# Reordering of the FFN's activation sums, their deferred quadrant difference, and issue-order edges around the first up-projection factors

A Trainium2 kernel in Tile, reviewed for correctness before it was run.

## The reference

~~~python
import math
import jax, jax.numpy as jnp
from jax import lax
import numpy as np
D_MODEL = 2048
BATCH = 1
SEQ = 512
DEPTH = 1
CHUNK = 64
LEFT_CHUNKS = 8
BAND = LEFT_CHUNKS + 1
MIX_WIDTH = D_MODEL
ATTN_WIDTH = MIX_WIDTH // 2
POOL_WIDTH = MIX_WIDTH - ATTN_WIDTH
HEAD_DIM = 128
N_HEADS = ATTN_WIDTH // HEAD_DIM
REL_CLIP = 128
POOL_WINDOWS = (2, 4, 8, 16)
N_POOL_GROUPS = len(POOL_WINDOWS)
POOL_GROUP = POOL_WIDTH // N_POOL_GROUPS
IN_WIDTH = 3 * ATTN_WIDTH + POOL_WIDTH
D_FF = 5632
CONV_WIDTH = 3
NORM_EPS = 1e-6
kernel_name = "hybrid_chunked_attn_multiscale_pool_convffn"
def rms_norm(x, g):
    xf = x.astype(jnp.float32)
    y = xf * lax.rsqrt(jnp.mean(xf * xf, axis=-1, keepdims=True) + NORM_EPS)
    return (y * g.astype(jnp.float32)).astype(x.dtype)
def _band_bias_index():
    q_pos = np.arange(CHUNK) + LEFT_CHUNKS * CHUNK
    k_pos = np.arange(BAND * CHUNK)
    rel = np.clip(q_pos[:, None] - k_pos[None, :], -REL_CLIP, REL_CLIP)
    return (rel + REL_CLIP).astype(np.int32)
def chunked_attention(q, k, v, rel_bias):
    B, S, H, Dh = q.shape
    N = S // CHUNK
    qc = q.reshape(B, N, CHUNK, H, Dh)
    pad = ((0, 0), (LEFT_CHUNKS * CHUNK, 0), (0, 0), (0, 0))
    kc = jnp.pad(k, pad).reshape(B, N + LEFT_CHUNKS, CHUNK, H, Dh)
    vc = jnp.pad(v, pad).reshape(B, N + LEFT_CHUNKS, CHUNK, H, Dh)
    scale = 1.0 / math.sqrt(Dh)
    scores = jnp.concatenate(
        [jnp.einsum('bnqhd,bnkhd->bnhqk', qc, kc[:, j:j + N],
                    preferred_element_type=jnp.float32) for j in range(BAND)],
        axis=-1) * scale
    bias = rel_bias.astype(jnp.float32)[:, _band_bias_index()]
    scores = scores + bias[None, None]
    key_chunk = np.repeat(np.arange(BAND), CHUNK)
    valid = (jnp.arange(N)[:, None] + key_chunk[None, :]) >= LEFT_CHUNKS
    scores = jnp.where(valid[None, :, None, None, :], scores, jnp.float32(-1e30))
    probs = jax.nn.softmax(scores, axis=-1).astype(v.dtype)
    out = 0.0
    for j in range(BAND):
        out = out + jnp.einsum('bnhqk,bnkhd->bnqhd',
                               probs[..., j * CHUNK:(j + 1) * CHUNK], vc[:, j:j + N])
    return out.reshape(B, S, H, Dh)
def multiscale_pool(u, pool_w, pool_scale):
    B, S, _ = u.shape
    uf = u.astype(jnp.float32)
    cs = jnp.cumsum(uf, axis=1)
    pos_count = jnp.arange(1, S + 1, dtype=jnp.float32)
    groups = []
    for g, w in enumerate(POOL_WINDOWS):
        sl = slice(g * POOL_GROUP, (g + 1) * POOL_GROUP)
        csg = cs[..., sl]
        shifted = jnp.pad(csg, ((0, 0), (w, 0), (0, 0)))[:, :S]
        count = jnp.minimum(pos_count, jnp.float32(w))[None, :, None]
        groups.append((csg - shifted) / count - uf[..., sl])
    pooled = jnp.stack(groups, axis=2).astype(u.dtype)
    mixed = jnp.einsum('bsgc,gcd->bsgd', pooled, pool_w).reshape(B, S, POOL_WIDTH)
    return mixed * pool_scale
def causal_dwconv(u, conv_w, conv_b):
    S = u.shape[1]
    up = jnp.pad(u, ((0, 0), (CONV_WIDTH - 1, 0), (0, 0)))
    out = conv_b
    for t in range(CONV_WIDTH):
        out = out + up[:, t:t + S] * conv_w[t]
    return out
def setup_inputs(seed: int = 0) -> dict:
    key = jax.random.key(seed)
    ks = jax.random.split(key, 16)
    f32 = jnp.float32
    nrm = lambda k, shape, s: jax.random.normal(k, shape, f32) * s
    gain = lambda k, n: 1.0 + 0.02 * jax.random.normal(k, (DEPTH, n), f32)
    return {
        "x": nrm(ks[0], (BATCH, SEQ, D_MODEL), 1.0),
        "pre_mix_g": gain(ks[1], D_MODEL),
        "w_in": nrm(ks[2], (DEPTH, D_MODEL, IN_WIDTH), D_MODEL ** -0.5),
        "rel_bias": nrm(ks[3], (DEPTH, N_HEADS, 2 * REL_CLIP + 1), 0.1),
        "pool_w": nrm(ks[4], (DEPTH, N_POOL_GROUPS, POOL_GROUP, POOL_GROUP), POOL_GROUP ** -0.5),
        "pool_scale": gain(ks[5], POOL_WIDTH),
        "w_o": nrm(ks[6], (DEPTH, MIX_WIDTH, D_MODEL), MIX_WIDTH ** -0.5),
        "post_mix_g": gain(ks[7], D_MODEL),
        "pre_ffn_g": gain(ks[8], D_MODEL),
        "w_up": nrm(ks[9], (DEPTH, D_MODEL, 2 * D_FF), D_MODEL ** -0.5),
        "conv_w": nrm(ks[10], (DEPTH, CONV_WIDTH, 2 * D_FF), CONV_WIDTH ** -0.5),
        "conv_b": nrm(ks[11], (DEPTH, 2 * D_FF), 0.01),
        "w_down": nrm(ks[12], (DEPTH, D_FF, D_MODEL), D_FF ** -0.5),
        "post_ffn_g": gain(ks[13], D_MODEL),
    }
def reference(x, pre_mix_g, w_in, rel_bias, pool_w, pool_scale, w_o, post_mix_g,
              pre_ffn_g, w_up, conv_w, conv_b, w_down, post_ffn_g):
    B, S, _ = x.shape
    for l in range(DEPTH):
        h = rms_norm(x, pre_mix_g[l])
        z = h @ w_in[l]
        q = z[..., :ATTN_WIDTH].reshape(B, S, N_HEADS, HEAD_DIM)
        k = z[..., ATTN_WIDTH:2 * ATTN_WIDTH].reshape(B, S, N_HEADS, HEAD_DIM)
        v = z[..., 2 * ATTN_WIDTH:3 * ATTN_WIDTH].reshape(B, S, N_HEADS, HEAD_DIM)
        u = z[..., 3 * ATTN_WIDTH:]
        a = chunked_attention(q, k, v, rel_bias[l]).reshape(B, S, ATTN_WIDTH)
        p = multiscale_pool(u, pool_w[l], pool_scale[l])
        m = jnp.concatenate([a, p], axis=-1) @ w_o[l]
        x = x + rms_norm(m, post_mix_g[l])
        h = rms_norm(x, pre_ffn_g[l])
        up = causal_dwconv(h @ w_up[l], conv_w[l], conv_b[l])
        y = (jax.nn.gelu(up[..., :D_FF], approximate=True) * up[..., D_FF:]) @ w_down[l]
        x = x + rms_norm(y, post_ffn_g[l])
    return x
_drawn_inputs = setup_inputs
def setup_inputs(seed=0):
    import zlib
    import numpy as np
    out = dict(_drawn_inputs(seed))
    spreads = {}
    factors = {'pre_mix_g': 3.249,
     'rel_bias': 5.425,
     'pool_scale': 3.342,
     'post_mix_g': 3.428,
     'pre_ffn_g': 3.434,
     'conv_b': 6.831,
     'post_ffn_g': 4.813}
    for name, (base, spread) in spreads.items():
        noise = np.random.default_rng([zlib.crc32(name.encode()), seed]).standard_normal(out[name].shape)
        drawn = base * np.exp(spread * noise) if base else spread * noise
        out[name] = __import__('jax').numpy.asarray(drawn.astype(out[name].dtype))
    for name, factor in factors.items():
        out[name] = (out[name] * factor).astype(out[name].dtype)
    return out
~~~

## The kernel before

This version passed the check below.

Parts that the change does not touch are left out, as marked.

~~~python
import math
from contextlib import ExitStack, nullcontext
import concourse.bass as bass
import concourse.tile as tile
from concourse import mybir
from concourse._compat import with_exitstack
from concourse.masks import make_identity
F32 = mybir.dt.float32
F32R = mybir.dt.float32r
AF = mybir.ActivationFunctionType
ALU = mybir.AluOpType
AX = mybir.AxisListType
P = 128
S = 512
D = 2048
NT = S // P
KD = D // P
CHUNK = 64
HEADS = 8
DH = 128
ATTN = HEADS * DH
WINDOWS = (2, 4, 8, 16)
F = 5632
KF = F // P
EPS = 1e-6
WARM = 9
NU = KF // 2
PLAIN = 1
CU = 4
AHEAD = 3
SCALE = 1.0 / math.sqrt(DH)
PAD = 16
WIDE = S + 64
V_PREMIX = 0
V_PREFFN = V_PREMIX + KD
V_PSCALE = V_PREFFN + KD
V_CONV = V_PSCALE + 8
V_ALL = V_CONV + 4 * 2 * KF
# ... lines 39 to 42 left out
class Weights:
    def __init__(self, specs, load, made, ahead, raws):
        self.specs, self.load, self.made, self.ahead, self.tiles, self.used = specs, load, made, ahead, [], 0
        self.limit, self.raws, self.loaded = len(specs), raws, []
    def prefetch(self, n=None):
        self.prefetch_to(self.used + (self.ahead if n is None else n))
    def prefetch_to(self, upto):
        upto = min(self.limit, upto)
        while len(self.tiles) < upto:
            while len(self.loaded) < min(self.limit, len(self.tiles) + 1 + self.raws):
                self.loaded.append(self.load(*self.specs[len(self.loaded)]))
            self.tiles.append(self.made(*self.loaded[len(self.tiles)]))
    def get(self, name, ahead=None):
        assert self.specs[self.used][0] == name, (self.specs[self.used][0], name)
        self.used += 1
        self.prefetch(0)
        self.prefetch(ahead)
        tile_, self.tiles[self.used - 1] = self.tiles[self.used - 1], None
        return tile_
@with_exitstack
def encoder_layer(ctx: ExitStack, tc: tile.TileContext, x, xT, vecs, rel, post_mix, post_ffn,
                  w_qk, w_v, w_u, pool_w, w_o, w_up, w_down, out):
    nc = tc.nc
    ctx.enter_context(tc.manual_schedule(engines={mybir.EngineType.PE}))
    const = ctx.enter_context(tc.tile_pool(name="const", bufs=1))
    phase = ctx.enter_context(ExitStack())
    big = phase.enter_context(tc.tile_pool(name="big", bufs=1))
    mixing = ctx.enter_context(ExitStack())
    psum = ctx.enter_context(tc.tile_pool(name="psum", bufs=8, space=bass.MemoryType.PSUM))
    dram = ctx.enter_context(tc.tile_pool(name="dram", bufs=1, space=bass.MemoryType.DRAM))
    def place(pool, n):
        pool.tile([P, n // 4], F32, tag="place", bufs=1, name="place")
    place(const, 96)
    def bank(name):
        return psum.tile([P, 512], F32, tag="ps", name=name)
    def acc8(name, which, dt=F32):
        return acc.tile([P, 2048], dt, tag="acc" + which, bufs=2, name=name)
    def raw4(name):
        return big.tile([P, 1024], F32, tag="raw", bufs=5, name=name)
    def w4(name):
        return big.tile([P, 1024], F32R, tag="w4", bufs=8, name=name)
    vec = const.tile([P, V_ALL], F32, name="vec")
    nc.sync.dma_start(vec[:, :V_CONV], vecs[:, :V_CONV])
    ident = const.tile([P, P], F32, name="ident")
    make_identity(nc, ident)
    ones = const.tile([P, 1], F32, name="ones")
    nc.vector.memset(ones, 1.0)
    early = const.tile([P, P], F32, name="early")
    nc.vector.memset(early, 0.0)
    table = const.tile([P, 1], F32, name="table")
    nc.scalar.activation(table, ones, AF.Copy)
    mhalf = const.tile([P, NT], F32, name="mhalf")
    nc.vector.memset(mhalf, -0.5)
    idle = bank("idle")
    for _ in range(WARM):
        nc.tensor.matmul(idle[:, :P], early, early, start=True, stop=True)
    def col(v, i):
        return vec[:, v + i:v + i + 1]
    def split(hi, lo, src, scale=None):
        if scale is None:
            rounded = nc.scalar.activation(hi, src, AF.Copy)
            rest = nc.vector.tensor_sub(lo, src, f32(hi))
        else:
            rounded = nc.scalar.activation(hi, src, AF.Copy, scale=scale)
            rest = nc.vector.scalar_tensor_tensor(lo, src, scale, f32(hi), op0=ALU.mult, op1=ALU.subtract)
        split.last, split.rest = rounded.ins, rest.ins
        return rounded.ins
    def load_w(name, src, a, b):
        n = a * b
        raw = raw4(name + "r")
        flat_ = len(src.shape) == 2
        load_w.last = nc.sync.dma_start(
            raw[:, :n] if flat_ else raw[:, :n].rearrange("p (a b) -> p a b", a=a), src).ins
        return name, raw, n, a
    def round_w(name, raw, n, a):
        hi, lo = w4(name + "h"), w4(name + "l")
        split(hi[:, :n], lo[:, :n], raw[:, :n])
        return tuple(v[:, :n].rearrange("p (a b) -> p a b", a=a) for v in (hi, lo))
    def mm3(ps, l, r, first, last, onto=False):
        nc.tensor.matmul(ps, l[0], r[0], start=first, stop=False, skip_group_check=onto)
        low = ps if len(r[1].shape) == 2 else ps.rearrange("p (a b) -> p a b", a=2)
        nc.tensor.matmul(low, l[0], r[1], start=False, stop=False, skip_group_check=onto)
        nc.tensor.matmul(ps, l[1], r[0], start=False, stop=last, skip_group_check=onto)
    def mm2(ps, w, pairs, fresh, turned):
        def wide(kb, last):
            nc.tensor.matmul(ps, w[0][:, kb], pairs[kb][0], start=fresh and not kb, stop=last,
                             skip_group_check=not fresh)
        def narrow(kb, last):
            pair, hi = pairs[kb]
            sl = slice(hi * pair.shape[-1] // 2, (hi + 1) * pair.shape[-1] // 2)
            nc.tensor.matmul(ps[:, sl], w[1][:, kb], pair[:, sl], start=False, stop=last,
                             skip_group_check=not fresh)
        n = len(pairs)
# ... lines 136 to 138 left out
    def new_pair(name, a, b):
        return big.tile([P, 2, a, b], F32R, tag="hT", bufs=4, name=name)
    AT = (1, 0), (2, 3)
    def new_gT():
        return [big.tile([P, 4, 4, S // 2], F32R, tag="hT", bufs=4, name=f"gT{i}") for i in range(4)]
# ... lines 144 to 169 left out
    def qk_specs(h):
        return [[(f"{what}{h}_{i}", w_qk[h, n, i], 8, P) for i in range(2)] for n, what in enumerate("qk")]
    VORDER = tuple(range(8)), (4, 5, 6, 7, 0, 1, 2, 3)
    def v_specs(i):
# ... lines 174 to 178 left out
    WO = 1, 2, 5, 3, 6, 7, 4
    wo_sum = {i: [dram.tile([P, 8, 512], F32, name=f"wt{i}{cc}") for cc in range(2)] for i in (5, 6, 7, 4)}
# ... lines 181 to 183 left out
    def wo_specs(i, cc):
        whole = wo_sum[i][cc] if i in wo_sum else wo_block(cc, *{1: (0, 0), 2: (1, 0), 3: (1, 1)}[i])
        parts = [slice(2 * k, 2 * k + 2) for k in range(4)]
        return [(f"wo{i}_{cc}_{k}", whole[:, sl, :], 2, 512)
                for k, sl in enumerate(parts)]
    def first_block(cc, j, l):
        cs = slice(l * D // 2 + cc * S, l * D // 2 + (cc + 1) * S)
        return w_down[:2 * P * CU, cs].rearrange("(u j p) n -> p u j n", j=2, p=P)[:, :, j, :]
    READY = (0, 1), (1, 1), (0, 2)
    ready_w = {at: [dram.tile([P, CU, S], F32, name=f"rw{at[0]}{at[1]}{p}") for p in "hl"] for at in READY}
    ready_parts = [(at, j) for at in READY for j in range(2)]
    specs = v_specs(0)
    FIRST_PART = len(specs)
# ... lines 197 to 213 left out
    first_sum = {i: [dram.tile([P, CU, S], F32, name=f"t{i}{cc}") for cc in range(2)] for i in (5, 7, 6, 4)}
    def sums_in_dram():
        def pace():
            v = const.tile([P, 1], F32, tag="pace", bufs=4, name="pace")
# ... lines 218 to 250 left out
    RR = const.tile([P, 2, S], F32, name="RR")
    R, ssum = RR[:, 0, :], RR[:, 1, :]
    rt = const.tile([P, NT], F32, name="rt")
    T = S // 2
    hsum, early_x, mixing_w = (ctx.enter_context(ExitStack()) for _ in range(3))
    place(hsum.enter_context(tc.tile_pool(name="place_ph", bufs=1, side="right")), 224)
    ph = hsum.enter_context(tc.tile_pool(name="ph", bufs=1, side="right", reuse_waits="tile"))
    px = early_x.enter_context(tc.tile_pool(name="px", bufs=1, reuse_waits="tile"))
    ms = {i: ph.tile([P, 8, 2, T], F32R, tag=f"s{i}", name=f"s{i}") for i in (5, 3, 6)}
    xt = {q: px.tile([P, 4, S], F32, tag=f"x{q}", name=f"xT{q}") for q in (2, 3, 0, 1)}
# ... lines 261 to 283 left out
    zqk = [dram.tile([P, 2, S], F32, name=f"zqk{h}") for h in range(HEADS)]
    vd = [dram.tile([P, NT, 512], F32, name=f"vd{i}") for i in range(2)]
    pooled = dram.tile([P, 6, S], F32, name="pooled")
# ... lines 287 to 308 left out
    def scaled(q):
        for kb in range(4 * q, 4 * q + 4):
            v = xt[q][:, kb % 4, :]
            with tc.issue_after(last_split):
                if kb == 8:
                    nc.scalar.activation(ssum, v, AF.Square)
                else:
                    sq = px.tile([P, S], F32, tag="sq", bufs=2, name="sq")
# ... lines 317 to 321 left out
    def x_sums():
        for i in range(2):
            yield from scaled(2 + i)
            yield from scaled(i)
            a11, a21, a12, a22 = (xt[2 * k + i][:, :, t * T:(t + 1) * T] for k in range(2) for t in range(2))
            def keep(n, v):
                split(*(ms[n][:, 4 * i:4 * i + 4, p, :] for p in range(2)), v)
            nc.vector.tensor_sub(a22, a22, a21)
# ... lines 330 to 337 left out
    class Pairs:
        RAW, AHEAD = 8, 4
# ... lines 340 to 347 left out
        def load(self, k, i):
            def raw(what, tile_, m, kh):
                load_w.last = nc.sync.dma_start(tile_, w_qk[k + 1, m, kh]).ins
                self.raw[k, what] = tile_
            if i == 1:
                raw("x", raw4("wx") if not k else p0.tile([P, 1024], F32, tag="wx", bufs=3, name="wx"), 0, 0)
# ... lines 354 to 356 left out
            elif i == 5:
                raw("y", raw4("wy") if k else p0.tile([P, 1024], F32, tag="wx", bufs=3, name="wy"), 1, 1)
# ... lines 359 to 375 left out
        def prefetch(self, n):
# ... lines 377 to 384 left out
            if over > 0:
                weights.prefetch_to(FIRST_PART + 1 + over)
        def get(self):
            while self.order[self.used][0] is None:
                self.used += 1
# ... lines 390 to 396 left out
    for n, _ in enumerate(v_steps(0, psv)):
# ... lines 398 to 401 left out
        if n == 9:
# ... lines 403 to 405 left out
            p0 = mixing_w.enter_context(tc.tile_pool(name="p0", bufs=1, reuse_waits="tile"))
# ... lines 407 to 409 left out
    def z_tile():
        return p0.tile([P, 2, S], F32, tag="z", bufs=2, name="z")
# ... lines 412 to 417 left out
    BANK = {1: "a", 6: "a", 7: "a", 4: "a", 5: "g", 3: "g", 2: "d"}
    FIRST = 1, 5, 2
    TURNED = 6, 7, 4
# ... lines 421 to 426 left out
    def qk_tile(tag, n, bufs=1):
        return p0.tile([P, n, 2, T], F32, tag=tag, bufs=bufs, name=tag)
# ... lines 429 to 462 left out
    def restore():
        for i in range(2):
            v = p0.tile([P, 1024], F32, tag="wx", bufs=3, name=f"xr{i}").rearrange("p (a b) -> p a b", a=4)
# ... lines 466 to 489 left out
    acc = mixing.enter_context(tc.tile_pool(name="acc", bufs=1, reuse_waits="tile"))
# ... lines 491 to 493 left out
    with tc.tile_pool(name="p1", bufs=2, reuse_waits="tile") as p1:
        def t512(tag, dt=F32, bufs=2):
            return p1.tile([P, S], dt, tag=tag, bufs=bufs, name=tag)
        recip = p1.tile([P, len(WINDOWS), PAD], F32, name="recip", bufs=1)
# ... lines 498 to 501 left out
        for tag, bufs in (("u", 1), ("us", 2)):
            p1.tile([P, WIDE], F32, tag=tag, bufs=bufs, name="place")
        t512("bias", bufs=2)
        for tag, dt in (("zq", F32), ("qkh", F32R), ("qkl", F32R)):
            p1.tile([P, 2, S], dt, tag=tag, bufs=1, name="place")
        pth = p1.tile([P, 1408], F32R, tag="pth", bufs=1, name="pth")
        ptl = p1.tile([P, 1408], F32R, tag="ptl", bufs=1, name="ptl")
        PT_AT, PT_Q = (0, 512, 896, 1152), (0, P, 2 * P, 2 * P)
# ... lines 510 to 527 left out
        def load_z(h):
            state["z", h] = p1.tile([P, 2, S], F32, tag="zq", bufs=1, name="zq")
            with tc.issue_after(load_w.last if h == 1 else restore.last):
                nc.sync.dma_start(state["z", h], zqk[h])
        def ready_head(h):
# ... lines 533 to 535 left out
            pair = [p1.tile([P, 2, S], F32R, tag="qk" + p, bufs=1, name="qk" + p) for p in "hl"]
# ... lines 537 to 549 left out
        def scores(h):
# ... lines 551 to 559 left out
            for t in range(NT):
# ... lines 561 to 564 left out
                nm = p1.tile([P, 1], F32, tag="st", bufs=16, name="nm")
                nc.vector.tensor_reduce(nm, s[:, :n], axis=AX.X, op=ALU.max, negate=True)
                sm = p1.tile([P, 1], F32, tag="st", bufs=16, name="sm")
                nc.scalar.activation(s[:, :n], s[:, :n], AF.Exp, bias=nm, accum_out=sm)
                rs = p1.tile([P, 1], F32, tag="st", bufs=16, name="rs")
# ... lines 570 to 592 left out
        def pool_keep(g, j, ps):
            w = WINDOWS[g]
            u = p1.tile([P, WIDE], F32, tag="u", bufs=1, name="u")[:, :PAD + S]
# ... lines 596 to 598 left out
            while step < w:
                nxt = p1.tile([P, WIDE], F32, tag="us", bufs=2, name="us")[:, :PAD + S]
# ... lines 601 to 604 left out
            edge = p1.tile([P, PAD], F32, tag="uf", bufs=4, name="uf")
# ... lines 606 to 712 left out
        ONTO = 6, 3, 7, 4
# ... lines 714 to 733 left out
    x2d = [dram.tile([P, D], F32, name=f"x2d{t}") for t in range(2, NT)]
    place(ctx.enter_context(tc.tile_pool(name="place", bufs=1, side="right")), 224)
    summed = ctx.enter_context(ExitStack())
    sums_pool = summed.enter_context(tc.tile_pool(name="ps", bufs=1, side="right", reuse_waits="tile"))
    p3 = mixing.enter_context(tc.tile_pool(name="p3", bufs=1, reuse_waits="tile"))
    def h8(n, name, dt=F32):
        return sums_pool.tile([P, 2048], dt, tag=f"h{n}", name=name)
    if True:
# ... lines 742 to 745 left out
        small = p3.tile([P, 64], F32, name="small")
# ... lines 747 to 760 left out
        def square(v, total):
            junk = p3.tile([P, D // 2], F32, tag="junk", name="junk")
# ... lines 763 to 771 left out
        for cc in range(2):
            add_out(y11, cc, wo_product(2, cc, a12))
        for v, w in zip(half(0, 0), half(0, 1)):
            nc.vector.scalar_tensor_tensor(v, v, -1.0, w, op0=ALU.mult, op1=ALU.subtract)
# ... lines 776 to 788 left out
        s3 = wo_left("s3", 0, 0)
        a22 = wo_left("a22", 1, 1, [acc8(f"a22{p}", "A", F32R).rearrange("p (a b) -> p a b", a=8) for p in "hl"])
        def finish(y, cc, ps, t0, l, at):
            add_out(y, cc, ps)
# ... lines 793 to 805 left out
        def x2(t0, y, l, cs):
            for t in range(2):
                v = xn[t0 + t][:, l * D // 2 + cs.start:l * D // 2 + cs.stop]
                nc.vector.scalar_tensor_tensor(v, y[:, t, cs], rm[:, t0 + t, l:l + 1], v, op0=ALU.mult, op1=ALU.add)
        def keep_x(t0, behind=None):
            for t in range(t0, t0 + 2):
                for l in range(2):
                    with tc.issue_after(behind) if behind else nullcontext():
                        square(xn[t][:, l * D // 2:(l + 1) * D // 2], ssq2[:, t, l:l + 1])
                nc.sync.dma_start(x2d[t - 2] if t >= 2 else out[t * P:(t + 1) * P, :], xn[t])
# ... lines 816 to 820 left out
        hn, wholes = {}, {}
        def quarter(k, t, i):
            return tuple(hT[2 * k + i][:, :, at, :] for at in AT[t])
        def turn_back(t0, pair, ps):
# ... lines 825 to 834 left out
            if pair % 2:
                i = pair // 2 % 2
                split(*quarter(pair // 4, t0 // 2, i), v[:, 4 * i:4 * i + 4, :])
        def whole_tile(v):
            return v.rearrange("p (a b) -> p a b", a=8)
# ... lines 840 to 850 left out
        for t in range(2):
            hn[t] = h8(t, f"hn{t}")
            for l in range(2):
                cs = slice(l * D // 2, (l + 1) * D // 2)
                nc.scalar.activation(hn[t][:, cs], xn[t][:, cs], AF.Copy, scale=rn[:, t:t + 1])
        wholes[0, 0] = whole_tile(h8(5, "a11"))
        for cc in range(2):
            add_out(y22, cc, wo_product(7, cc, s3))
        for t in range(2):
            square(y22[:, t, :], ssq[:, 2 + t, 0:1])
        scaled(y22, 1)
        wholes[1, 0] = whole_tile(acc8("a12", "B"))
        load_x(2, acc8("x2", "B"))
        def finish_last(cc, ps):
# ... lines 865 to 868 left out
        def first_half(q):
            for i in range(2):
                turn_back(0, (0, 1, 4, 5, 2, 3, 6, 7)[2 * q + i], wo_banks[4 + (2 * q + i) % 4])
        finish_last(0, wo_product(4, 0, a22, first_half))
        load_x(3, h8(0, "x3"))
        class Factors:
            RAW, AHEAD = 10, 4
            def __init__(self):
                n = 2 * NU - PLAIN
                self.alone, self.open = (1, 2, 3, n - 1), False
                place_of = {1: 0, 6: 8, 2: 2, 7: 10, 5: 4, 4: 12, 3: 6}
                begin = [(0, 1), (1, 1), (0, 2), (2, 1), (1, 2), (3, 1), (2, 2), (3, 2)]
                lone = {5: 0, 3: 2, 6: 4, 7: 6, 4: 8}
                end = [(n - 1, 5), (n - 2, 6), (n - 1, 3), (n - 1, 1), (n - 2, 7), (n - 1, 6), (n - 2, 4),
                       (n - 1, 7), (n - 1, 2), (n - 1, 4)]
                order = sorted([(1 if (k, i) == (1, 5) else 5 * k + at, k, i) for k in range(4) for i, at in lone.items()] +
                               [(18.5 + 7 * (k - 4) + at, k, i) for k in range(4, n) for i, at in place_of.items()])
                self.order = begin + [(k, i) for _, k, i in order if (k, i) not in begin + end] + end
                self.order[8:8] = [("w", q) for q in range(4 * PLAIN)]
                self.raw, self.made, self.loaded, self.used, self.early = {}, [], 0, 0, {}
            def block(self, k, m, kh):
                return w_up[(PLAIN + k) // 2, (PLAIN + k) % 2, m, kh]
            def load(self, k, i):
                def raw(what, tile_, m, kh):
                    nc.sync.dma_start(tile_, self.block(k, m, kh))
                    self.raw[k, what] = tile_
                if k == "w":
                    weights.loaded.append(weights.load(*specs[len(weights.loaded)]))
                    return
                if i == 1 and (k, "w") not in self.raw:
                    raw("w" if k in self.alone else "x", raw4("wx") if k < 4 else raw_x("wx"), 0, 0)
                elif i == 5 and k in self.alone[:3]:
                    raw("x", raw_x("wx"), 0, 0)
                    self.add(k, "x", 1, 0)
                elif i == 5 and k == self.alone[-1]:
                    raw("w", raw_x("wx"), 0, 0)
                    raw("x", raw_x("wx"), 1, 0)
                elif i == 3:
                    raw("y", raw4("wy"), 1, 1)
                elif i == 2:
                    raw("z", raw4("wz"), 0, 1)
            def add(self, k, what, m, kh):
                nc.gpsimd.dma_start(self.raw[k, what], self.block(k, m, kh), accum_op=ALU.add)
            def make(self, k, i):
                if k == "w":
                    weights.tiles.append(weights.made(*weights.loaded[len(weights.tiles)]))
                    self.made.append(None)
                elif (k, i) in self.early:
                    self.made.append(self.early.pop((k, i)))
                else:
                    self.made.append(self.parts(k, i))
            def parts(self, k, i):
                what = {1: "w" if k in self.alone else "x", 3: "y", 7: "y", 2: "z"}.get(i, "x")
                v = self.raw[k, what]
                if (k, i) == (self.alone[-1], 5):
                    nc.vector.tensor_add(v, v, self.raw[k, "w"])
                hi, lo = w4("wfh"), w4("wfl")
                split(hi, lo, v)
                if i == 1 and k not in self.alone:
                    self.add(k, "x", 1, 0)
                elif i == 5:
                    self.add(k, "x", 1, 1)
                elif i == 6:
                    self.add(k, "x", 0, 1)
                elif i == 3:
                    self.add(k, "y", 1, 0)
                return tuple(v.rearrange("p (a b) -> p a b", a=8) for v in (hi, lo))
            def prefetch(self, n):
                ahead = self.used + n + self.RAW - self.AHEAD
                ahead = ahead if self.open else min(ahead, 12)
                while self.loaded < min(len(self.order), ahead) and n > 0:
                    self.load(*self.order[self.loaded])
                    self.loaded += 1
                while len(self.made) < min(len(self.order), self.used + n):
                    self.make(*self.order[len(self.made)])
            def get(self):
                self.used += 1
                self.prefetch(0)
                self.prefetch(self.AHEAD if self.open else min(self.AHEAD - 1, 9 - self.used))
                v, self.made[self.used - 1] = self.made[self.used - 1], None
                return v
        factors = Factors()
        ps4 = wo_product(4, 1, a22, lambda q: factors.prefetch(q + 1))
        finish_last(1, ps4)
        norm(2)
# ... lines 954 to 965 left out
    NC = (NU - 2) // CU
    H, C = S // 2, D // 2
    gd = [[dram.tile([P, CU, 2, H], F32, name=f"gd{c}_{i}") for i in range(2)] for c in range(NC)]
    gd_last = [dram.tile([P, 2, S], F32, name=f"gd{u}") for u in (NU - 2, NU - 1)]
    sums = {n: dram.tile([2 * P, C], F32, name=f"sum{n}") for n in ("11", "12", "21", "22")}
    pr = None
    later, turns = {}, {}
    def right_tile(tag, name, dt=F32R):
        n = turns[tag] = turns.get(tag, -1) + 1
        if later and n % (2 + LATER[tag]) >= 2:
            return later[tag](name, dt)
        return pr.tile([P, CU, S], dt, tag=tag, bufs=2, name=name)
    LATER = {"raw1": 1, "wh": 2, "wl": 1}
    def raw1(name, dt=F32):
        return right_tile("raw1", name, dt)
    def right(c, cc):
# ... lines 982 to 987 left out
        b = {}
        order = yield
        while True:
            i = order
            if (c, (cc, i)) in ready_first:
                hi, lo = right_tile("wh", "bh"), right_tile("wl", "bl")
                for v, source in zip((hi, lo), ready_w[cc, i]):
                    with tc.issue_after(first_right.part) if first_right.part else nullcontext():
                        first_right.part = nc.gpsimd.dma_start(v, source.bitcast(F32R)).ins
                order = yield hi, lo
                continue
            if c == 0:
                v = first_right(cc, i, raw1 if (ORDER0.index((cc, i)) - len(ready_first)) % 5 < 3 else later["raw2"])
            else:
                for jl in {1: (11, 12), 6: (22,), 2: (21,)}.get(i, ()):
                    b[jl] = load(jl // 10 - 1, jl % 10 - 1)
                if i == 5:
# ... lines 1005 to 1013 left out
            split(hi, lo, v)
            order = yield hi, lo
    def first_right(cc, i, ring):
        v = ring(f"t{i}")
        source = first_sum[i][cc] if i in first_sum else first_block(cc, *{2: (1, 0), 3: (1, 1)}[i])
        with tc.issue_after(first_right.last) if first_right.last else nullcontext():
            first_right.last = nc.sync.dma_start(v, source).ins
        return v
    first_right.last = first_right.part = None
    ready_first = [(0, at) for at in READY]
    ORDER = 1, 5, 6, 3, 7, 2, 4
    ORDER0 = tuple((cc, i) for i in (1, 2, 5, 6, 3, 7, 4) for cc in range(2))
    CHAIN = {1: "a", 6: "a", 7: "a", 4: "a", 5: "g", 3: "g", 2: "d"}
    ENDS = {2: "11", 3: "12", 7: "22", 4: "21"}
# ... lines 1028 to 1074 left out
    if True:
# ... lines 1076 to 1097 left out
        def product(u, g, z):
# ... lines 1099 to 1110 left out
            else:
                product.last = g
        def plain_z(ps):
            z = new_z()
            for j, sign in enumerate((1.0, -1.0)):
                nc.scalar.activation(z[:, j, :], ps[j], AF.Copy, scale=sign)
            return z
        T = S // 2
# ... lines 1119 to 1121 left out
                return hs[i][kb // 4][:, kb % 4].rearrange("p a b -> p (a b)"), 0
            k, t = {1: (0, 0), 7: (0, 1), 2: (1, 0), 4: (1, 1)}[i]
            return hT[2 * k + kb // 4][:, kb % 4, 2 * t:2 * t + 2].rearrange("p a b -> p (a b)"), 1 - t
        def raw_x(name):
            n = raw_x.n = raw_x.n + 1
            return holder(("x01", "x23")[n // 2 % 2])[n % 2]
        raw_x.n = -1
        def h_sums():
            def keep(n, i, at, v):
                hs.setdefault(n, {})[i] = h8(at, f"h{n}{i}", F32R).rearrange("p (a b c) -> p a b c", a=4, b=2)
                split(*(hs[n][i][:, :, p, :] for p in range(2)), v)
            halves = [[wholes[k, t][:, 4 * i:4 * i + 4, :] for k in range(2) for t in range(2)] for i in range(2)]
            for i, (a11, a21, a12, a22) in enumerate(halves):
                nc.vector.tensor_sub(a22, a22, a21)
                keep(5, i, (1, 0)[i], a22)
                nc.vector.tensor_sub(a21, a11, a21)
            for i, (a11, a21, a12, a22) in enumerate(halves):
                nc.vector.scalar_tensor_tensor(a22, a22, -1.0, a11, op0=ALU.mult, op1=ALU.subtract)
                nc.vector.scalar_tensor_tensor(a12, a22, -1.0, a12, op0=ALU.mult, op1=ALU.subtract)
                keep(3, i, (3, 2)[i], a12)
            for i, (a11, a21, a12, a22) in enumerate(halves):
                keep(6, i, (4, 5)[i], a22)
            return [v[1] for v in halves]
        banks, gates = {}, {}
        zs = {}
        def pair_tile(tag, n, bufs=1):
            return p3.tile([P, n, 2, T], F32, tag=tag, bufs=bufs, name=tag)
        def wide(v):
            return v.rearrange("p a b c -> p (a b c)")
        def keep(k, i):
            if i == 1:
                banks[k, "d"] = bank(f"qd_{k}")
                keep.copied = nc.scalar.activation(banks[k, "d"], banks[k, "a"], AF.Copy).ins
            elif i == 2:
                v, d = first_parts[:, k % 4, :], banks.pop((k, "d"))
                zs[k, "1"] = v
                nc.scalar.activation(v, d[:, :T], AF.Copy)
                nc.vector.tensor_add(v, d[:, T:], v)
# ... lines 1160 to 1164 left out
            elif i == 6:
                m = raw_x("zm") if k == end else holder("m8")[2]
                zs[k, "m"] = m.rearrange("p (a b c) -> p a b c", a=2, b=2)
                v = wide(zs[k, "m"][:, :1])
                keep.copied = nc.scalar.activation(v, banks[k, "a"], AF.Copy).ins
                nc.vector.tensor_add(v, banks[k, "g"] if k < 4 else banks.pop((k, "g")), v)
                if k < 4:
                    nc.vector.tensor_add(v, banks.pop((k, "e")), v)
            elif i == 7:
                v = wide(zs[k, "m"][:, 1:])
                keep.copied = nc.scalar.activation(v, banks[k, "a"], AF.Copy).ins
                nc.vector.tensor_add(v, banks.pop((k, "g")) if k < 4 else zs.pop((k, "5")), v)
            elif i == 4:
# ... lines 1178 to 1192 left out
        def seven(k, i):
            w = factors.get()
            at = "e" if i == 3 and k < 4 else BANK[i]
            fresh = i in (1, 5) or at == "e"
# ... lines 1197 to 1205 left out
        first_parts = p3.tile([P, 4, T], F32, tag="junk", name="first_parts")
        end = factors.alone[-1]
        def start(k, i):
            seven(k, i)
            keep(k, i)
        def turn(*which):
            for pair in which:
                turn_back(2, pair, bank(f"xt{pair}"))
        for k, i in factors.order[:7]:
            start(k, i)
        turn(0, 1)
        behind_h = [(split.last, split.rest)]
        start(3, 2)
        turn(2, 3)
        behind_h.append((split.last, split.rest))
        factors.open = True
        turn(4, 5)
        ups = [bank(f"up0_{j}") for j in range(2)]
        for q in range(4):
            factors.used += 1
            factors.prefetch(0)
            with ExitStack() as behind_split:
                for ins in behind_h[q] if q < 2 else ():
                    behind_split.enter_context(tc.issue_after(ins))
                factors.prefetch((1, 2, 3, factors.AHEAD)[q])
            w = weights.get(f"w00_{q}", 0)
            for kb in range(4 * q, 4 * q + 4):
                for j in range(2):
                    mm3(ups[j], part(w, j, slice(kb % 4 * P, (kb % 4 + 1) * P)), g_both(hT, kb),
                        kb == 0, kb == KD - 1)
            more_sums(1)
            if not q:
                turn(6, 7)
            if q == 1:
                factors.early[0, 3] = factors.parts(0, 3)
                a21_11 = h_sums()
        first_z = plain_z(ups)
        rights, firsts = [right(0, cc) for cc in range(2)], []
        for r in rights:
            next(r)
        def next_first():
            cc, i = ORDER0[len(firsts)]
            r = rights[cc].send(i)
            firsts.append((firsts[0][0] if firsts else first_left(), r))
        for k, i in factors.order[8 + 4 * PLAIN:]:
            seven(k, i)
            keep(k, i)
            if (k, i) == (1, 5):
                for at in range(2):
                    split(*quarter(0, 1, at), a21_11[at])
            if (k, i) == (0, 6):
                with tc.issue_after(keep.copied):
                    gates[0] = gate(0, first_z)
            if (k, i) in ((2, 7), (5, 1)):
                u, z = zs.pop("late")
                with tc.issue_after(keep.copied):
                    gates[u] = gate(u, z)
            if (k, i) == (end, 6):
                summed.close()
                pr = ctx.enter_context(tc.tile_pool(name="pr", bufs=2, side="right", reuse_waits="tile"))
            if (k, i) == (end, 6):
                next_first()
            elif (k, i) == (end - 1, 4):
                next_first()
        for cc, (l, r) in enumerate(firsts):
            multiply(cc, 1, l, r)
    mixing.close()
    phase.close()
    with tc.tile_pool(name="p4", bufs=2, reuse_waits="tile") as p4:
        def ring(tag, shape, n):
            return lambda name, dt=F32: p4.tile([P, *shape], dt, tag=tag, bufs=n, name=name)
# ... lines 1277 to 1280 left out
        product_part = later["part"] = ring("part", (2, S), 5)
        for tag, n in LATER.items():
            later[tag] = ring(tag, (CU, S), n)
        for r in (product_part, later["wh"], half_g, later["raw1"], raw2, later["wl"], scratch, slot_h, slot_l):
# ... lines 1285 to 1288 left out
        def left(c):
            def load(i):
                g = half_g(f"gc{i}")
                nc.sync.dma_start(g, gd[c][i])
                return [g[:, :, j, :] for j in range(2)]
            i = yield
            a11, a12 = load(0)
            v = {1: a11, 2: a12}
            while True:
                if 7 not in v and (c or i not in (1, 2)):
                    a21, a22 = load(1)
                    s = scratch("s")
                    v.update({5: s, 7: a21, 6: s, 3: s, 4: a22})
                if i == 5:
                    nc.vector.tensor_sub(s, a22, a21)
                if i == 6:
                    nc.vector.scalar_tensor_tensor(s, s, -1.0, a11, op0=ALU.mult, op1=ALU.subtract)
                if i == 3:
                    nc.vector.scalar_tensor_tensor(s, a12, -1.0, s, op0=ALU.mult, op1=ALU.subtract)
                if i == 7:
                    nc.vector.tensor_sub(a21, a11, a21)
                hi, lo = slot_h("ah", F32R), slot_l("al", F32R)
                split(hi, lo, v[i])
                i = yield hi, lo
        def factors():
            for c in range(NC):
                ls, made = left(c), {}
                next(ls)
                rs = rights
                if c:
                    rs = [right(c, cc) for cc in range(2)]
                    for r in rs:
                        next(r)
                order = [(cc, i) for cc in range(2) for i in ORDER]
                for cc, i in order if c else ORDER0[2:]:
                    with ExitStack() as behind:
                        if c == 0 and ((cc, i) == (1, 2) or i in (5, 6)):
                            for ins in first_split:
                                behind.enter_context(tc.issue_after(ins))
                        r = rs[cc].send(i)
                    if i not in made:
                        made[i] = ls.send(i)
                        if (c, i) == (0, 2):
                            first_split = split.last, split.rest
                    yield c, cc, i, made[i], r
        ready = []
        def next_product():
            c, cc, i, l, r = ready.pop(0)
            multiply(cc, i, l, r)
            keep_product(c, cc, i)
        for f in factors():
            ready.append(f)
            if firsts:
                firsts.pop(0)
                with tc.issue_after(split.last):
                    keep_product(0, len(ready) - 1, 1)
            if len(ready) == 2 and product.last is not None:
                with tc.issue_after(first_right.part):
                    nc.gpsimd.dma_start(gd_last[1], product.last)
                product.last = None
            if len(ready) > AHEAD:
                next_product()
# ... lines 1351 to 1388 left out
        def piece(tag, bufs, n=S):
            return p4.tile([P, n], F32, tag=tag, bufs=bufs, name=tag)
        parts, scaled, ssqs, befores = [[] for _ in range(NT)], [[] for _ in range(NT)], {}, {}
        def last(t, cols):
            ps = bank(f"yl{t}")[:, :cols.stop - cols.start]
            for i in range(2):
# ... lines 1395 to 1451 left out
def kernel(x, pre_mix_g, w_in, rel_bias, pool_w, pool_scale, w_o, post_mix_g,
# ... lines 1453 to 1480 left out
    for name, a in ins.items():
        a = np.ascontiguousarray(a)
        arrays[f"in_{name}"] = a
        aps.append(nc.dram_tensor(f"in_{name}", a.shape, mybir.dt.from_np(a.dtype), kind="ExternalInput").ap())
    out = nc.dram_tensor("out_0", (S, D), F32, kind="ExternalOutput").ap()
# ... lines 1486 to 1490 left out
~~~

## The change

The change shortens the vector and scalar work that stands between the turned activations and the first fast-matrix-product steps. `h_sums` now finishes the sums for factors 5 and 3 half by half, then those for factor 6. The difference `a11 - a21`, needed only for a later quarter, moves to just after step `(1, 5)`. A helper, `behind_all`, queues groups of instructions behind earlier splits, so that the weights for `(0, 6)`, the sums for factor 6 and the deferred difference are issued in the wanted order. Step `(2, 5)` also moves slightly later.

~~~diff
--- before.py
+++ after.py
@@ -1,6 +1,6 @@
 import math
-from contextlib import ExitStack, nullcontext
+from contextlib import ExitStack, contextmanager, nullcontext
 import concourse.bass as bass
 import concourse.tile as tile
 from concourse import mybir
 from concourse._compat import with_exitstack
@@ -76,8 +76,14 @@
     def bank(name):
         return psum.tile([P, 512], F32, tag="ps", name=name)
     def acc8(name, which, dt=F32):
         return acc.tile([P, 2048], dt, tag="acc" + which, bufs=2, name=name)
+    @contextmanager
+    def behind_all(instructions):
+        with ExitStack() as stack:
+            for ins in instructions:
+                stack.enter_context(tc.issue_after(ins))
+            yield
     def raw4(name):
         return big.tile([P, 1024], F32, tag="raw", bufs=5, name=name)
     def w4(name):
         return big.tile([P, 1024], F32R, tag="w4", bufs=8, name=name)
@@ -880,13 +886,13 @@
                 begin = [(0, 1), (1, 1), (0, 2), (2, 1), (1, 2), (3, 1), (2, 2), (3, 2)]
                 lone = {5: 0, 3: 2, 6: 4, 7: 6, 4: 8}
                 end = [(n - 1, 5), (n - 2, 6), (n - 1, 3), (n - 1, 1), (n - 2, 7), (n - 1, 6), (n - 2, 4),
                        (n - 1, 7), (n - 1, 2), (n - 1, 4)]
-                order = sorted([(1 if (k, i) == (1, 5) else 5 * k + at, k, i) for k in range(4) for i, at in lone.items()] +
+                order = sorted([({(1, 5): 1, (2, 5): 12.5}.get((k, i), 5 * k + at), k, i) for k in range(4) for i, at in lone.items()] +
                                [(18.5 + 7 * (k - 4) + at, k, i) for k in range(4, n) for i, at in place_of.items()])
                 self.order = begin + [(k, i) for _, k, i in order if (k, i) not in begin + end] + end
                 self.order[8:8] = [("w", q) for q in range(4 * PLAIN)]
-                self.raw, self.made, self.loaded, self.used, self.early = {}, [], 0, 0, {}
+                self.raw, self.made, self.loaded, self.used, self.early, self.behind = {}, [], 0, 0, {}, {}
             def block(self, k, m, kh):
                 return w_up[(PLAIN + k) // 2, (PLAIN + k) % 2, m, kh]
             def load(self, k, i):
                 def raw(what, tile_, m, kh):
@@ -915,9 +921,10 @@
                     self.made.append(None)
                 elif (k, i) in self.early:
                     self.made.append(self.early.pop((k, i)))
                 else:
-                    self.made.append(self.parts(k, i))
+                    with behind_all(self.behind.get((k, i), ())):
+                        self.made.append(self.parts(k, i))
             def parts(self, k, i):
                 what = {1: "w" if k in self.alone else "x", 3: "y", 7: "y", 2: "z"}.get(i, "x")
                 v = self.raw[k, what]
                 if (k, i) == (self.alone[-1], 5):
@@ -1133,16 +1140,18 @@
             halves = [[wholes[k, t][:, 4 * i:4 * i + 4, :] for k in range(2) for t in range(2)] for i in range(2)]
             for i, (a11, a21, a12, a22) in enumerate(halves):
                 nc.vector.tensor_sub(a22, a22, a21)
                 keep(5, i, (1, 0)[i], a22)
-                nc.vector.tensor_sub(a21, a11, a21)
-            for i, (a11, a21, a12, a22) in enumerate(halves):
                 nc.vector.scalar_tensor_tensor(a22, a22, -1.0, a11, op0=ALU.mult, op1=ALU.subtract)
                 nc.vector.scalar_tensor_tensor(a12, a22, -1.0, a12, op0=ALU.mult, op1=ALU.subtract)
                 keep(3, i, (3, 2)[i], a12)
-            for i, (a11, a21, a12, a22) in enumerate(halves):
-                keep(6, i, (4, 5)[i], a22)
-            return [v[1] for v in halves]
+            behind_h.append((split.last, split.rest))
+            factors.behind[0, 6] = behind_h[-1]
+            with behind_all(behind_h[-1]):
+                for i, (a11, a21, a12, a22) in enumerate(halves):
+                    keep(6, i, (4, 5)[i], a22)
+            behind_h.append((split.last, split.rest))
+            return halves
         banks, gates = {}, {}
         zs = {}
         def pair_tile(tag, n, bufs=1):
             return p3.tile([P, n, 2, T], F32, tag=tag, bufs=bufs, name=tag)
@@ -1224,10 +1233,10 @@
         for q in range(4):
             factors.used += 1
             factors.prefetch(0)
             with ExitStack() as behind_split:
-                for ins in behind_h[q] if q < 2 else ():
-                    behind_split.enter_context(tc.issue_after(ins))
+                if q < 2:
+                    behind_split.enter_context(behind_all(behind_h[q]))
                 factors.prefetch((1, 2, 3, factors.AHEAD)[q])
             w = weights.get(f"w00_{q}", 0)
             for kb in range(4 * q, 4 * q + 4):
                 for j in range(2):
@@ -1237,9 +1246,9 @@
             if not q:
                 turn(6, 7)
             if q == 1:
                 factors.early[0, 3] = factors.parts(0, 3)
-                a21_11 = h_sums()
+                halves = h_sums()
         first_z = plain_z(ups)
         rights, firsts = [right(0, cc) for cc in range(2)], []
         for r in rights:
             next(r)
@@ -1250,10 +1259,12 @@
         for k, i in factors.order[8 + 4 * PLAIN:]:
             seven(k, i)
             keep(k, i)
             if (k, i) == (1, 5):
-                for at in range(2):
-                    split(*quarter(0, 1, at), a21_11[at])
+                with behind_all(behind_h[-1]):
+                    for at, (a11, a21, a12, a22) in enumerate(halves):
+                        nc.vector.tensor_sub(a21, a11, a21)
+                        split(*quarter(0, 1, at), a21)
             if (k, i) == (0, 6):
                 with tc.issue_after(keep.copied):
                     gates[0] = gate(0, first_z)
             if (k, i) in ((2, 7), (5, 1)):
~~~

## The check

The check is the build for the chip, then a run in the instruction-level simulator with its race detector on. The run must end, and the outputs must be finite and agree with the reference within bounds. The ways it can end:

A. it passes
B. a data race: two accesses to the same memory (SBUF, PSUM or DRAM) that nothing orders, a PSUM bank conflict among them
C. a semaphore race: a wait that different increments can meet, or an increment or clear that is not ordered with a wait and can change what the wait sees
D. deadlock or hang: instructions wait on each other for ever, whether the build finds the cycle, the simulator stops, or the run times out
E. NaN or inf turns up in an output or on the way
F. wrong values: finite, but they differ from the reference by more than the check allows
G. a read of memory that was never written or still holds another tile's data, or an access out of bounds
H. the build refuses the kernel: no space, an operand or instruction that the hardware rules do not allow, or a check of the builder such as low-precision accumulation
I. the chip stops the program with an error

## The review, before the run

**Slots of the `h` tags (highest risk).** `h8(n, ...)` allocates from `sums_pool` with tag `h{n}`, and that pool has `bufs=1`. Each tag therefore holds one live tile.

- `wholes[0, 0] = whole_tile(h8(5, "a11"))` puts `a11` in the only slot of `h5`. `turn_back(0, ...)` fills it.
- In `h_sums`, `keep(6, i, (4, 5)[i], a22)` with i = 1 allocates `h8(5, "h61")`, which is the same slot.
- The first write of `h61` must wait for the release of `a11`, and that release depends on every accessor of `a11`.

Before the change, the accessors inside `h_sums` were `tensor_sub(a21, a11, a21)` in loop one and the `scalar_tensor_tensor(a22, a22, -1.0, a11, ...)` in loop two. Both came ahead of `keep(6, ...)`, so the slot was free by then.

After the change, `nc.vector.tensor_sub(a21, a11, a21)` runs after `(k, i) == (1, 5)`. It is traced after `h61` is written, yet it still reads both halves of `a11`. The release of `a11` now waits for these two subtractions.

Out-of-order scheduling could have saved this, since DVE is not under `manual_schedule` and the subtraction's data have long been ready. The new edge forbids it. The subtraction sits in `with behind_all(behind_h[-1])`. The last entry is the one appended after the loop over `keep(6, ...)`, so it holds the `split.last` and `split.rest` of `keep(6, 1)`. `split.rest` is the DVE instruction that writes the low part of `h61`. The cycle is:

1. The write of `h61` needs slot `h5`.
2. Slot `h5` needs the release of `a11`.
3. The release needs `tensor_sub(a21, a11, a21)` for i = 0 and 1.
4. That subtraction must issue after `split.rest` of `keep(6, 1)`, which writes `h61`.

No other slot can break the cycle, because `bufs=1`. The omitted lines could only help by moving `a11` elsewhere, but the first-half turns have already filled this tile and the diff changes no placement. The scheduler should report the slot deadlock during the build.

**Arithmetic.** Safe. `a22` becomes `a22 - a21`, then `-(a22 - a21) - a11`. `a12` becomes `a11 + a22 - a21 - a12`. Factor 6 uses the second `a22`. Moving `a21 = a11 - a21` later changes none of these, because `a21` is read only in its old form before that point.

**`a21` and the target quarter.** `quarter(0, 1, at)` was already overwritten at `(1, 5)`. Its tile readers and writers are tracked.

**Tags h0 to h4.** `keep(5)` takes h1 then h0, `keep(3)` takes h3 then h2, and `keep(6, 0)` takes h4. The shown users of h0 and h1 (`hn`, `x3`) are earlier, and these slot choices are unchanged.

**`factors.behind[0, 6]`.** It is set during q = 1. With 8 starts plus two weight steps, `used` is 10 and `prefetch(2)` makes 12 entries, which ends at the last `("w", q)`. `(0, 6)` is entry 15 and is made at q = 3, so the edge is in place in time.

**Order of `(2, 5)`.** Key 12.5 puts it after `(2, 3)` at 12 and before `(2, 6)` at 14. The raw `x` tile is still loaded and split at 5 before 6 needs it. The calls of `raw_x` for k = 1, 2, 3 keep their relative order. For k < 4, factor 3 uses bank `e`, so it does not need `g` open. Opening `g` later lowers PSUM pressure.

**`behind_all`.** It enters each `issue_after` in an `ExitStack` and yields once. The replaced use at q < 2 is equivalent.

**Semaphores, dtypes and shapes.** Tile generates all waits, and no operand shape or dtype changes.

The least trusted place is the deferred read of `a11` against `keep(6, 1, 5, a22)`.

Chances: A 5%, B 1%, C 1%, D 86%, E 0%, F 2%, G 3%, H 2%, I 0%.

Forecast: D

## The result

The version deadlocked.

~~~text
DeadlockException: Deadlock detected!
Tile x23_5753 (needed by I-5754, InstDMACopy from kernel.py::899) is waiting for a slot of tag 'accB' of pool 'acc' (bufs=2); all of that tag's slots are held by a12_5003, x01_5497.
Tile wz_5916 (needed by I-5917, InstDMACopy from kernel.py::899) is waiting for a slot of tag 'raw' of pool 'big' (bufs=5); all of that tag's slots are held by wx_5150, wy_5500, wy_5547, wy_5646, wy_5810.
Tile h30_5593 (needed by I-5594, InstActivation from kernel.py::109) is waiting for a slot of tag 'h3' of pool 'ps' (bufs=1); all of that tag's slots are held by a22_5257.
Tile h31_5602 (needed by I-5603, InstActivation from kernel.py::109) is waiting for a slot of tag 'h2' of pool 'ps' (bufs=1); all of that tag's slots are held by a21_5256.
If the tiles on a line above must be live at the same time, raise bufs= for their tag or give some of them another tag.
  line 1497, in kernel: with tile.TileContext(nc) as tc:
~~~

## The repair

A later version passed the same check. Against the failing version:

~~~diff
--- before.py
+++ after.py
@@ -1,11 +1,11 @@
 import math
-from contextlib import ExitStack, contextmanager, nullcontext
+from contextlib import ExitStack, nullcontext
 import concourse.bass as bass
 import concourse.tile as tile
 from concourse import mybir
 from concourse._compat import with_exitstack
 from concourse.masks import make_identity
 F32 = mybir.dt.float32
 F32R = mybir.dt.float32r
 AF = mybir.ActivationFunctionType
 ALU = mybir.AluOpType
@@ -71,24 +71,18 @@
     psum = ctx.enter_context(tc.tile_pool(name="psum", bufs=8, space=bass.MemoryType.PSUM))
     dram = ctx.enter_context(tc.tile_pool(name="dram", bufs=1, space=bass.MemoryType.DRAM))
     def place(pool, n):
         pool.tile([P, n // 4], F32, tag="place", bufs=1, name="place")
     place(const, 96)
     def bank(name):
         return psum.tile([P, 512], F32, tag="ps", name=name)
     def acc8(name, which, dt=F32):
         return acc.tile([P, 2048], dt, tag="acc" + which, bufs=2, name=name)
-    @contextmanager
-    def behind_all(instructions):
-        with ExitStack() as stack:
-            for ins in instructions:
-                stack.enter_context(tc.issue_after(ins))
-            yield
     def raw4(name):
         return big.tile([P, 1024], F32, tag="raw", bufs=5, name=name)
     def w4(name):
         return big.tile([P, 1024], F32R, tag="w4", bufs=8, name=name)
     vec = const.tile([P, V_ALL], F32, name="vec")
     nc.sync.dma_start(vec[:, :V_CONV], vecs[:, :V_CONV])
     ident = const.tile([P, P], F32, name="ident")
     make_identity(nc, ident)
     ones = const.tile([P, 1], F32, name="ones")
@@ -881,23 +875,24 @@
             RAW, AHEAD = 10, 4
             def __init__(self):
                 n = 2 * NU - PLAIN
                 self.alone, self.open = (1, 2, 3, n - 1), False
                 place_of = {1: 0, 6: 8, 2: 2, 7: 10, 5: 4, 4: 12, 3: 6}
                 begin = [(0, 1), (1, 1), (0, 2), (2, 1), (1, 2), (3, 1), (2, 2), (3, 2)]
                 lone = {5: 0, 3: 2, 6: 4, 7: 6, 4: 8}
                 end = [(n - 1, 5), (n - 2, 6), (n - 1, 3), (n - 1, 1), (n - 2, 7), (n - 1, 6), (n - 2, 4),
                        (n - 1, 7), (n - 1, 2), (n - 1, 4)]
-                order = sorted([({(1, 5): 1, (2, 5): 12.5}.get((k, i), 5 * k + at), k, i) for k in range(4) for i, at in lone.items()] +
+                order = sorted([({(1, 5): 1, (2, 5): 1.5}.get((k, i), 5 * k + at), k, i) for k in range(4) for i, at in lone.items()] +
                                [(18.5 + 7 * (k - 4) + at, k, i) for k in range(4, n) for i, at in place_of.items()])
                 self.order = begin + [(k, i) for _, k, i in order if (k, i) not in begin + end] + end
                 self.order[8:8] = [("w", q) for q in range(4 * PLAIN)]
-                self.raw, self.made, self.loaded, self.used, self.early, self.behind = {}, [], 0, 0, {}, {}
+                self.raw, self.made, self.loaded, self.used = {}, [], 0, 0
+                self.early = {}
             def block(self, k, m, kh):
                 return w_up[(PLAIN + k) // 2, (PLAIN + k) % 2, m, kh]
             def load(self, k, i):
                 def raw(what, tile_, m, kh):
                     nc.sync.dma_start(tile_, self.block(k, m, kh))
                     self.raw[k, what] = tile_
                 if k == "w":
                     weights.loaded.append(weights.load(*specs[len(weights.loaded)]))
                     return
@@ -916,20 +911,19 @@
             def add(self, k, what, m, kh):
                 nc.gpsimd.dma_start(self.raw[k, what], self.block(k, m, kh), accum_op=ALU.add)
             def make(self, k, i):
                 if k == "w":
                     weights.tiles.append(weights.made(*weights.loaded[len(weights.tiles)]))
                     self.made.append(None)
                 elif (k, i) in self.early:
                     self.made.append(self.early.pop((k, i)))
                 else:
-                    with behind_all(self.behind.get((k, i), ())):
-                        self.made.append(self.parts(k, i))
+                    self.made.append(self.parts(k, i))
             def parts(self, k, i):
                 what = {1: "w" if k in self.alone else "x", 3: "y", 7: "y", 2: "z"}.get(i, "x")
                 v = self.raw[k, what]
                 if (k, i) == (self.alone[-1], 5):
                     nc.vector.tensor_add(v, v, self.raw[k, "w"])
                 hi, lo = w4("wfh"), w4("wfl")
                 split(hi, lo, v)
                 if i == 1 and k not in self.alone:
                     self.add(k, "x", 1, 0)
@@ -1135,28 +1129,27 @@
         raw_x.n = -1
         def h_sums():
             def keep(n, i, at, v):
                 hs.setdefault(n, {})[i] = h8(at, f"h{n}{i}", F32R).rearrange("p (a b c) -> p a b c", a=4, b=2)
                 split(*(hs[n][i][:, :, p, :] for p in range(2)), v)
             halves = [[wholes[k, t][:, 4 * i:4 * i + 4, :] for k in range(2) for t in range(2)] for i in range(2)]
             for i, (a11, a21, a12, a22) in enumerate(halves):
                 nc.vector.tensor_sub(a22, a22, a21)
                 keep(5, i, (1, 0)[i], a22)
+                nc.vector.tensor_sub(a21, a11, a21)
                 nc.vector.scalar_tensor_tensor(a22, a22, -1.0, a11, op0=ALU.mult, op1=ALU.subtract)
+                keep(6, i, (4, 5)[i], a22)
+            for i, (a11, a21, a12, a22) in enumerate(halves):
                 nc.vector.scalar_tensor_tensor(a12, a22, -1.0, a12, op0=ALU.mult, op1=ALU.subtract)
-                keep(3, i, (3, 2)[i], a12)
-            behind_h.append((split.last, split.rest))
-            factors.behind[0, 6] = behind_h[-1]
-            with behind_all(behind_h[-1]):
-                for i, (a11, a21, a12, a22) in enumerate(halves):
-                    keep(6, i, (4, 5)[i], a22)
-            behind_h.append((split.last, split.rest))
-            return halves
+            for i in range(2):
+                split(*quarter(0, 1, i), halves[i][1])
+            for i in range(2):
+                keep(3, i, (3, 2)[i], halves[i][2])
         banks, gates = {}, {}
         zs = {}
         def pair_tile(tag, n, bufs=1):
             return p3.tile([P, n, 2, T], F32, tag=tag, bufs=bufs, name=tag)
         def wide(v):
             return v.rearrange("p a b c -> p (a b c)")
         def keep(k, i):
             if i == 1:
                 banks[k, "d"] = bank(f"qd_{k}")
@@ -1228,48 +1221,43 @@
         turn(2, 3)
         behind_h.append((split.last, split.rest))
         factors.open = True
         turn(4, 5)
         ups = [bank(f"up0_{j}") for j in range(2)]
         for q in range(4):
             factors.used += 1
             factors.prefetch(0)
             with ExitStack() as behind_split:
-                if q < 2:
-                    behind_split.enter_context(behind_all(behind_h[q]))
+                for ins in behind_h[q] if q < 2 else ():
+                    behind_split.enter_context(tc.issue_after(ins))
                 factors.prefetch((1, 2, 3, factors.AHEAD)[q])
             w = weights.get(f"w00_{q}", 0)
             for kb in range(4 * q, 4 * q + 4):
                 for j in range(2):
                     mm3(ups[j], part(w, j, slice(kb % 4 * P, (kb % 4 + 1) * P)), g_both(hT, kb),
                         kb == 0, kb == KD - 1)
             more_sums(1)
             if not q:
                 turn(6, 7)
             if q == 1:
                 factors.early[0, 3] = factors.parts(0, 3)
-                halves = h_sums()
+                h_sums()
         first_z = plain_z(ups)
         rights, firsts = [right(0, cc) for cc in range(2)], []
         for r in rights:
             next(r)
         def next_first():
             cc, i = ORDER0[len(firsts)]
             r = rights[cc].send(i)
             firsts.append((firsts[0][0] if firsts else first_left(), r))
         for k, i in factors.order[8 + 4 * PLAIN:]:
             seven(k, i)
             keep(k, i)
-            if (k, i) == (1, 5):
-                with behind_all(behind_h[-1]):
-                    for at, (a11, a21, a12, a22) in enumerate(halves):
-                        nc.vector.tensor_sub(a21, a11, a21)
-                        split(*quarter(0, 1, at), a21)
             if (k, i) == (0, 6):
                 with tc.issue_after(keep.copied):
                     gates[0] = gate(0, first_z)
             if (k, i) in ((2, 7), (5, 1)):
                 u, z = zs.pop("late")
                 with tc.issue_after(keep.copied):
                     gates[u] = gate(u, z)
             if (k, i) == (end, 6):
                 summed.close()
~~~

## Which parts matter

Each of these was run through the same check:

- only the part of the repair at lines 1237 to 1238 (from `if q < 2:`) of the failing version: deadlocked, as before
- only the part of the repair at lines 1250 to 1266 (from `halves = h_sums()`) of the failing version: gave wrong values ("output 0 (1, 512, 2048): relative error 7.503e-01 (under 2e-2 is asked for); farthest at (0, 316, 735): 9.657955169677734 for -23.862424850463867")
- the repair without its part at lines 2 to 2 (from `from contextlib import ExitStack, contextmanager, nullcontext`) of the failing version: passed the check
- the repair without its part at lines 894 to 894 (from `self.raw, self.made, self.loaded, self.used, self.early, self.behind =`) of the failing version: passed the check

## Why

**Tiles and slots.** Pool `ps` has `bufs=1`, so each tag `h0` to `h5` has one slot. The tool shows `a21_5256` in `h2` and `a22_5257` in `h3`. By name these are the tiles that `halves` unpacks as `a21` and `a22`. `h8(at, f"h{n}{i}", F32R)` with `(3, 2)[i]` puts `h30` in `h3` and `h31` in `h2`. A slot becomes free only when every accessor of its old tile is done, including accessors that come later in the code.

**Code order in the failing version:**

1. `keep(3, 0, ...)` writes `h30`, and `keep(3, 1, ...)` writes `h31`. The splits of the second go into `behind_h`.
2. `keep(6, i, (4, 5)[i], a22)` reads `a22` for both halves. It stands under `with behind_all(behind_h[-1])`, so behind the splits of `keep(3, 1)`. The splits of `keep(6, 1)` are then appended.
3. After step `(1, 5)`, `nc.vector.tensor_sub(a21, a11, a21)` and `split(*quarter(0, 1, at), a21)` are the last accesses to `a21`. They stand behind the splits of `keep(6, 1)`.

**The cycle.** The first write of `h31` needs `h2`, so it waits for the last accesses to `a21` in item 3. Those must issue after `keep(6, 1)`. That must issue after the splits of `keep(3, 1)`, which are the writers of `h31`.

In the earlier version `split(*quarter(0, 1, at), a21_11[at])` also came after `h31` in code. No issue edge held it back there, so it could be scheduled first.

**The other reported lines.** The first two of these follow from the cycle.
- `h30` waits for `a22`, whose readers in `keep(6)` stand behind the stuck `keep(3, 1)`.
- `x23` waits for `accB`, one slot of which is held by `a12`, an input of the stuck `keep(3)` splits.
- `wz` waits for `raw`. Its exact chain is not shown.

**A second cycle in the code.** `h61` takes `h5`, where `a11` lies. The deferred subtraction reads `a11` but stands behind `keep(6, 1)`, which writes `h61`. The message does not list it. A likely reason is that the writers of `h61` were still held by their edge and had not come to ask for a slot.

**What the runs decide.**
- The part at 1250 to 1266 removes the deferred block. Alone it ended the deadlock, with `keep(6)` still behind `keep(3, 1)`. The deferred, edge-bound accesses were therefore necessary, and the wait of `h30` on `a22` is no cycle by itself.
- That run gave wrong values because nothing then formed `a11 - a21` or wrote it to `quarter(0, 1, ...)`, which factor 7 reads. It silenced the deadlock and dropped work.
- The other half of the cure is in `h_sums`. `tensor_sub(a21, a11, a21)` returns to the first loop, and `split(*quarter(0, 1, i), halves[i][1])` comes before `keep(3, ...)`. `keep(6, ...)` also comes before `keep(3, ...)`, and the issue edges that the change added are gone. Every last reader of `a11`, `a21` and `a22` now precedes the tile that takes its slot. This is a real cure.
- The part at 1237 to 1238 alone still deadlocked; by the code it builds the same edges in another form. The repair passed without the import line and without line 894, so neither of those two is needed.

Not run on their own: the key `1.5` for `(2, 5)`, the removal of `behind_all` and of the `make` wrapper, and the `h_sums` part. The runs do not separate the `h2` cycle from the `h5` one, since removing the deferred block ends both. Whether dropping only the `behind_all` around the deferred block would suffice is also not run.

## On a chip

The build raised `DeadlockException`, so no program existed that could do harm on a chip. If the same order were forced by hand with semaphores, the waits could never be met and the kernel would hang. The Trainium skill's page "Debugging Trainium Hangs" names an unsatisfiable set of waits as a cause of hangs; nothing shown tests this kernel there.

## The review in hindsight

The letter was right. The deciding step was to see that the deferred `tensor_sub(a21, a11, a21)` extends the life of a tile whose slot a later `keep` needs, and that `with behind_all(behind_h[-1])` forbids the reordering that could have saved it.

The review built its cycle on `h5`, with `a11` and `h61`. That cycle stands in the code, but the message names `h2` and `h3`.

One step was weak: "The shown users of h0 and h1 (`hn`, `x3`) are earlier, and these slot choices are unchanged." Unchanged slots were taken to mean unchanged risk, although the change had pinned the last accesses to `a21` behind `keep(6, 1)` and the last readers of `a22` behind `keep(3, 1)`. The lines that place `a21` and `a22` in `h2` and `h3` are left out, so the exact pair could not be read. The review could have marked these tags as open instead of listing them among the safe points.

The review also did not follow the first new edge, which holds `keep(6)` behind `keep(3, 1)`. The reported cycle runs through that edge.

## What to carry to other kernels

When a change defers the last read of a tile in a one-slot tag, list the tiles that take that slot next and see whether their writers now come earlier in the code. The scheduler may still rescue such an order by running the late read first, until an issue-order edge pins it behind the new writer. So for each added `issue_after`, follow it together with the slot releases and look for a loop. Removing a deferred block can end the deadlock and yet drop needed work, so check the values too.
